# A change to a kernel

A Trainium2 kernel in raw Bass. Each change is traced through the code before it is run; then its result is given, and at the end why.

## The inputs

From the reference program:

~~~python
D_MODEL = 1024
BATCH = 1
SEQ = 1024
DEPTH = 1
DEC_BATCH = 1
DEC_SEQ = 32
PAST_LEN = 1024
CHUNK = 64
HA = 8
DKA = 128
DVA = 128
CONV_W = 4
QK_A = HA * DKA
VA = HA * DVA
C_CONV = 2 * QK_A + VA
HB = 8
DHB = 64
WB = HB * DHB
BAND_CHUNKS = 8
BAND_PAST = BAND_CHUNKS * CHUNK
REL_MIN = -(CHUNK - 1)
REL_MAX = 128
N_REL = REL_MAX - REL_MIN + 1
O_Z = C_CONV
O_B = O_Z + VA
O_A = O_B + HA
O_QKV_B = O_A + HA
O_GATE = O_QKV_B + 3 * WB
N_IN = O_GATE + 2 * D_MODEL
N_GROUPS = 4
EXP_PER_GROUP = 4
N_EXPERTS = N_GROUPS * EXP_PER_GROUP
D_EXPERT = 256
TOP_K = 2
ALPHA = (2 * DEPTH) ** 0.25
BETA_INIT = (8 * DEPTH) ** -0.25
LN_EPS = 1e-5
RMS_EPS = 1e-6
kernel_name = 'hybrid_streaming_encoder_step'
~~~

The reference program's inputs, by name, type and shape:

~~~text
x_prompt: float32 [1, 1024, 1024]
x_sample: float32 [1, 32, 1024]
c_prompt: float32 [1, 1024]
c_sample: float32 [1, 1024]
state_conv_a: float32 [1, 1, 3, 3072]
state_gdn: float32 [1, 1, 8, 128, 128]
cache_k_b: float32 [1, 1, 512, 8, 64]
cache_v_b: float32 [1, 1, 512, 8, 64]
ln_in_g: float32 [1024]
ln_in_b: float32 [1024]
w_mod: float32 [1, 1024, 6144]
b_mod: float32 [1, 6144]
w_in: float32 [1, 1024, 7696]
conv_w: float32 [1, 4, 3072]
a_log: float32 [1, 8]
dt_bias: float32 [1, 8]
gdn_norm_w: float32 [1, 128]
rel_bias: float32 [1, 8, 192]
w_up_a: float32 [1, 1024, 1024]
w_up_b: float32 [1, 512, 1024]
w_out: float32 [1, 1024, 1024]
ln1_g: float32 [1, 1024]
ln1_b: float32 [1, 1024]
w_rg: float32 [1, 1024, 4]
b_rg: float32 [1, 4]
w_re: float32 [1, 1024, 16]
b_re: float32 [1, 16]
w_gate_e: float32 [1, 16, 1024, 256]
w_up_e: float32 [1, 16, 1024, 256]
w_down_e: float32 [1, 16, 256, 1024]
ln2_g: float32 [1, 1024]
ln2_b: float32 [1, 1024]
~~~

## The kernel

This version passes the check below. Parts that the changes do not touch are left out, as marked.

~~~python
from contextlib import ExitStack
import numpy as np
import concourse.bass as bass
from concourse import mybir
F32 = mybir.dt.float32
F32R = mybir.dt.float32r
ALU = mybir.AluOpType
ACT = mybir.ActivationFunctionType
AX = mybir.AxisListType
P = 128
D = 1024
KD = D // P
PR = 1024
SR = 32
ROWS = PR + SR
TILES = PR // P + 1
PAD = TILES * P
NJ = 3
NW = ROWS // NJ
# ... lines 20 to 28 left out
DHB = 64
PAIRS = HB // 2
# ... lines 31 to 37 left out
MAXCH = 32
TCH = MAXCH + 4
RING = 4
TAB_E, TAB_S, TAB_END, TAB_N = 0, TCH, 2 * TCH, 2 * TCH + NE
# ... lines 42 to 53 left out
    def __init__(self, eng, sem, base=0):
        self.eng, self.sem, self.base, self.n = eng, sem, base, 0
# ... lines 56 to 63 left out
def flat2(ap):
    return ap.rearrange("p a b -> p (a b)")
# ... lines 66 to 69 left out
    def h(self, k, lo, hi):
        return [m[:, k, lo:hi] for m in self.hT]
# ... lines 72 to 85 left out
def sb(nc, ctx, name, shape, dtype=F32):
    return ctx.enter_context(nc.sbuf_tensor(name, shape, dtype))
def plain(ap):
    return ap.bitcast(F32)
def split_matmul(pe, out, lhsT, rhs, start, stop):
    (lh, ll), (rh, rl) = lhsT, rhs
    pe.matmul(out, lh, rh, start=start, stop=False)
    pe.matmul(out, lh, rl, start=False, stop=False)
    return pe.matmul(out, ll, rh, start=False, stop=stop)
# ... lines 95 to 100 left out
def phase_entry(nc, c):
# ... lines 102 to 104 left out
    LANE = P // GROUPS
    WM = 3
    BA = 2 * HA
# ... lines 108 to 110 left out
    with ExitStack() as ctx:
# ... lines 112 to 123 left out
        wba2 = [sb(nc, ctx, f"wba_{n}", [P, KD, BA], F32R) for n in ("high", "low")]
# ... lines 125 to 130 left out
        psm = ctx.enter_context(nc.psum_tensor("psm", [P, HALF], F32))
# ... lines 132 to 134 left out
        w_in = [c.sem(f"m_w{i}") for i in range(WM)]
# ... lines 136 to 138 left out
        c_in, id_in, small, lanes_zero, silu_done, nega_done, m_step, m_taken, b_ready, b_taken = (
            c.sem("n_" + n) for n in ("cin", "idin", "small", "lanes", "silu", "nega", "mstep", "mtaken", "bready", "btaken"))
# ... lines 141 to 143 left out
        dchain, eps_set, ba_T, g_raw, g_high, g_split = (
            c.sem("n_" + n) for n in ("chain", "eps", "baT", "graw", "ghigh", "gsplit"))
# ... lines 146 to 206 left out
                def high(w):
                    act.wait_ge(g_raw, 16 * (w + 1))
                    act.activation(c.w2[w][0][:, :, :], c.wraw[:, :, :], ACT.Copy).then_inc(g_high, 1)
# ... lines 210 to 239 left out
                def modulation(k):
                    pe.wait_ge(w_in[k % WM], 16 * (k // WM + 1))
                    for j in range(GROUPS):
                        mm = pe.matmul(psm[j * LANE:(j + 1) * LANE, :], lanes[:, k, :], wm[k % WM][:, j, :],
                                       start=(k == 0), stop=(k == KD - 1))
                    mm.then_inc(m_step, 1)
# ... lines 246 to 333 left out
def phase_deltanet(nc, c):
    d = c.d
    G3 = 3
    NGRP = TILES // G3
# ... lines 338 to 343 left out
    QB, KB, VB, ZB = range(4)
# ... lines 345 to 354 left out
    c.ahead = NEXT % 2
# ... lines 356 to 369 left out
        lo, hi = min(per * n, total), min(per * (n + 1), total)
# ... lines 371 to 378 left out
    use, count = {}, [0] * NGRP
# ... lines 380 to 389 left out
    with ExitStack() as ctx:
        def buf(name, shape):
            return sb(nc, ctx, name, shape)
        wraw, w2 = c.wraw, c.w2
# ... lines 394 to 403 left out
        HALVES = (slice(0, HB2), slice(HB2, P))
# ... lines 405 to 426 left out
        bank = [ctx.enter_context(nc.psum_tensor(f"bk{i}", [P, 512], F32)) for i in range(8)]
# ... lines 428 to 463 left out
        with nc.Block() as block:
# ... lines 465 to 469 left out
                def weights(w):
                    if w > EARLY:
                        weights_split(sp, w - 1)
                    head, b = jobs[w] if w < NEXT else (HA + 1, VB)
                    sp.dma_start(wraw[:, :, :], d["w_gdn"][head, b] if head < HA else d["w_att"][head - HA, b]).then_inc(s["w_raw"], 16)
# ... lines 475 to 513 left out
                def high(w):
                    if w > NEXT:
                        return
                    act.wait_ge(s["w_raw"], 16 * (w - EARLY + 1))
                    if w >= 2:
                        act.wait_ge(s["pj_ready"], NJ * (w - 1))
                    act.activation(w2[w % 2][0][:, :, :], wraw[:, :, :], ACT.Copy).then_inc(s["w_high"], 1)
# ... lines 521 to 687 left out
                def low(w):
                    if w > NEXT:
                        return
                    pool.wait_ge(s["w_high"], w - EARLY + 1)
                    hi, lo = w2[w % 2]
                    pool.tensor_tensor(lo[:, :, :], wraw[:, :, :], plain(hi[:, :, :]), ALU.subtract).then_inc(s["w_split"], 1)
# ... lines 694 to 713 left out
            def _(pe):
# ... lines 715 to 762 left out
                def norms(a):
                    pe.wait_ge(s["sq"], a + 1)
                    pe.wait_ge(free[1], use[a, "SQ", 1])
                    for t in range(TILES):
                        for rows in HALVES:
                            mm = pe.matmul(stg[1][rows, t:t + 1], tl(sqq, t)[:, rows], c.consts[:, C_ONE, 0:1], start=True, stop=True)
# ... lines 769 to 832 left out
                for i, m in enumerate((C_CUM, C_BLK, C_CH0, C_CH1)):
                    mm = pe.matmul(stg[0][:, i * TILES * HA:(i + 1) * TILES * HA], c.consts[:, m, :],
# ... lines 835 to 879 left out
            def _(dve):
# ... lines 881 to 910 left out
                def low(w):
                    dve.wait_ge(s["w_high"], w - EARLY + 1)
                    hi, lo = w2[w % 2]
                    dve.tensor_tensor(lo[:, :, :], wraw[:, :, :], plain(hi[:, :, :]), ALU.subtract).then_inc(s["w_split_v"], 1)
# ... lines 915 to 993 left out
                def second(h, a, name):
# ... lines 995 to 1048 left out
                    if name == "T_O":
                        dve.wait_ge(s["pj_taken"], 2 + NJ * (jobs.index((h, ZB)) + 1))
                        for g in range(NGRP):
                            src = take_from(dve, h, "T_O", g)
                            lo, hi = g * W3, min((g + 1) * W3, ROWS)
# ... lines 1054 to 1127 left out
def phase_attention(nc, c):
# ... lines 1129 to 1134 left out
    with ExitStack() as ctx:
        def buf(name, shape, dtype=F32):
            return sb(nc, ctx, name, shape, dtype)
        w = [buf(f"wa{i}", [P, KD, P]) for i in range(2)] + [c.wraw]
        w2 = [c.w2[1 - c.ahead], [buf(f"wa1_{n}", [P, KD, P], F32R) for n in ("high", "low")], c.w2[c.ahead]]
        qT = [c.raw[0], buf("qT1", [P, PAD])]
        kT = [c.raw[1], buf("kT1", [P, ROWS])]
        vT = c.raw[2]
# ... lines 1143 to 1148 left out
        yb = [buf(f"yb{i}", [P, ROWS]) for i in range(2)]
# ... lines 1150 to 1152 left out
        spare = [buf(f"spare{i}", [P, D]) for i in range(4)]
        sc = [ctx.enter_context(nc.psum_tensor(f"sc{i}", [P, 1024], F32)) for i in range(2)]
        pst = ctx.enter_context(nc.psum_tensor("pst", [P, 1024], F32))
        psy = ctx.enter_context(nc.psum_tensor("psy", [P, 512], F32))
        pj = ctx.enter_context(nc.psum_tensor("pja", [P, 512], F32))
# ... lines 1158 to 1167 stand in the diff
        def keys(t):
            if t == TILES - 1:
                return 0, KT, NKS
            first = max(0, t - KT + 1)
            return first, t - first + 1, (t - first + 1) * P
        def bcol(t):
            return 0 if t == TILES - 1 else (KT - keys(t)[1]) * P
        def unit(p, t, e):
            return 2 * (TILES * p + t) + e + 1
# ... lines 1177 to 1180 left out
        def job(p, o, j):
            return 3 * NJ * (p - 1) + NJ * o + j + 1
        with nc.Block() as block:
            @block.sync
            def _(sp):
                def weights(p):
                    for o, b in enumerate(ORDER):
                        if p == 1 and o == 0:
                            continue
                        if p > 1 and split(p - 1, o) > 0:
                            sp.wait_ge(s["w_split"], split(p - 1, o))
                        sp.dma_start(w[b][:, :, :], d["w_att"][p, b]).then_inc(s[f"w{b}"], 16)
# ... lines 1193 to 1197 left out
                def cache(p):
                    if p > 0:
                        sp.wait_ge(s["y_ready"], tile(p - 1, TILES - 1))
                    sp.dma_start(kc[:, :], d["k_cache"][p]).then_inc(s["k_in"], 16)
                    sp.dma_start(vc[:, :, :], d["v_cache"][p]).then_inc(s["v_in"], 16)
                def outputs(p):
# ... lines 1204 to 1207 left out
                    sp.dma_start(d["kb_p"][p], kT[i][:, PR - BAND:PR]).then_inc(s["kv_out"], 16)
                    sp.dma_start(d["kb_s"][p], kT[i][:, PR:ROWS]).then_inc(s["kv_out"], 16)
# ... lines 1210 to 1212 left out
                def modulation(i):
                    m, k, half = 1 + i // (2 * KD), i // 2 % KD, i % 2
                    if i >= RM:
                        sp.wait_ge(s["m_step"], (i - RM) // 2 + 1)
                    sp.dma_start(ring[i % RM].rearrange("p (n c) -> p n c", n=2),
                                 d["w_mod"][4 * m + 2 * half:4 * m + 2 * half + 2, :, k, :].rearrange("n p c -> p n c")).then_inc(wm_in[i % RM], 16)
                def gate_rows(m):
                    out = d["gate_rows"].rearrange("(g s k) c -> g s (k c)", g=4, s=2)
                    sp.wait_ge(s["m_taken"], 2 * m)
                    for g, sec in enumerate(ROW_SECTIONS):
                        for n in (2 * sec, 2 * sec + 1):
                            if n // 4 == m:
                                lo = n % 4 * 32
                                sp.dma_start(out[g][:, n % 2 * 512:n % 2 * 512 + 512], mod[lo:lo + 2, m - 1, :]).then_inc(s["rows_out"], 16)
                rows = d["b_mod"].rearrange("(m j c) -> j m c", m=3, j=4)
                sp.wait_ge(s["bm_zero"], 1)
                for j in range(4):
                    sp.dma_start(mod[32 * j:32 * j + 2, :, :], rows[j, 1:3].unsqueeze(0).to_broadcast([2, 2, 512])).then_inc(s["bm_in"], 16)
                sp.wait_ge(c.toep, 16 * HB)
                tables(0)
                weights(1)
                cache(0)
                for p in range(PAIRS):
                    if p == PAIRS - 1:
                        sp.wait_ge(s["sc_ready"], tile(p - 1, TILES - 1))
                        modulation(len(early))
                        sp.wait_ge(s["kv_out"], 64 * p)
# ... lines 1240 to 1248 stand in the diff
                        sp.wait_ge(s["w_split"], split(PAIRS - 1, 2))
                        sp.dma_start(c.wraw[:, :, :], d["w_gates"][0, 0]).then_inc(s["g_in"], 16)
                        for i in range(len(early)):
                            modulation(i)
                    if p + 2 < PAIRS:
                        weights(p + 2)
                    if p + 1 < PAIRS:
                        cache(p + 1)
                    else:
                        for i in range(RM, 2 * MSTEPS):
                            modulation(i)
                        for m in (1, 2):
                            gate_rows(m)
                    sp.wait_ge(s["y_taken"], tile(p, TILES - 1))
# ... lines 1263 to 1267 left out
            def _(act):
                def high(p, o):
                    b = ORDER[o]
                    if p == 1 and o == 0:
                        return
                    act.wait_ge(s[f"w{b}"], 16 * (p if o > 0 else p - 1))
                    if p > 1:
                        act.wait_ge(s["pj_ready"], job(p - 1, o, NJ - 1))
                    act.activation(w2[b][0][:, :, :], w[b][:, :, :], ACT.Copy).then_inc(s["w_high"], 1)
                def take(p, o, j):
                    act.wait_ge(s["pj_ready"], job(p, o, j))
                    dst = (qT[p % 2], kT[p % 2], vT)[ORDER[o]]
                    if ORDER[o] == 2:
                        act.wait_ge(s["vt_ready"], NJ * p)
# ... lines 1282 to 1286 left out
                    act.activation(dst[:, j * NW:(j + 1) * NW], pj[:, 0:NW], ACT.Copy).then_inc(s["pj_taken"], 1)
                def take_v(p, j):
                    act.wait_ge(s["vt_ready"], NJ * p + j + 1)
                    if p >= 2:
                        act.wait_ge(s["y_ready"], tile(p - 2, TILES - 1))
# ... lines 1292 to 1299 left out
                def soft(p, t, e):
                    nk = keys(t)[2]
                    act.wait_ge(s["x_ready"], unit(p, t, e))
                    if tile(p, t) > 2:
                        act.wait_ge(s["pt_ready"], unit(p, t, e) - 4)
                    act.activation(pr[tile(p, t) % 2][e][:, 0:nk], x[e][:, 0:nk], ACT.Exp, scale=SCALE, bias=num[:, e, 1:2],
                                   accum_out=num[:, e, 2:3]).then_inc(s["p_ready"], 1)
                def turned(p, t, e):
                    n = keys(t)[1]
                    act.wait_ge(s["pt_ready"], unit(p, t, e))
                    if t > 0 or p > 0:
                        act.wait_ge(s["y_ready"], tile(p, t) - 1)
# ... lines 1312 to 1314 left out
                        act.activation(pt[e][0:SR, BAND:W], pst[0:SR, BAND:W], ACT.Copy)
                        a = act.activation(pt[e][:, 0:BAND], pst[:, 0:BAND], ACT.Copy)
                    a.then_inc(s["pt_taken"], 1)
                for j in range(NJ):
                    take_v(0, j)
# ... lines 1320 to 1329 stand in the diff
                            soft(p, i, 0)
                            soft(p, i, 1)
                        if 1 <= i <= TILES:
                            turned(p, i - 1, 0)
                            turned(p, i - 1, 1)
                        if p + 1 < PAIRS and i < TILES:
# ... lines 1336 to 1341 stand in the diff
            @block.tensor
            def _(pe):
                def product(p, o, j, out):
                    b = ORDER[o]
                    if j == 0 and (p > 1 or o > 0):
                        pe.wait_ge(s["w_split"], split(p, o))
                    n = job(p, o, j)
                    if n > 1:
                        pe.wait_ge(s["pj_taken"], n - 1)
                    for k in range(KD):
                        mm = split_matmul(pe, out[:, 0:NW], [m[:, k, :] for m in w2[b]],
                                          c.h(k, j * NW, (j + 1) * NW), start=(k == 0), stop=(k == KD - 1))
                        if k == KD - 1:
                            mm.then_inc(s["pj_ready"], 1)
                        yield
                def products(p):
                    for o in range(3):
                        for j in range(NJ):
                            yield from product(p, o, j, pj)
                def turn_v(p, j):
                    if j == 0 and p > 0:
                        pe.wait_ge(s["pj_taken"], job(p, 0, NJ - 1))
# ... lines 1364 to 1369 left out
                    tr.then_inc(s["vt_ready"], 1)
                def scores(p, t):
                    if t == 0 and p == 0:
                        pe.wait_ge(s["qz"], 1)
# ... lines 1374 to 1381 left out
                    for a, b in cuts:
                        for e in range(2):
                            lo, hi = e * DHB, e * DHB + DHB
# ... lines 1385 to 1388 left out
                            mm = pe.matmul(sc[e][:, a:b], qT[p % 2][lo:hi, t * P:(t + 1) * P], rhs, start=True, stop=True)
# ... lines 1390 to 1399 left out
                def values(p, t, vjobs):
                    first, n, _ = keys(t)
                    pe.wait_ge(s["pt_taken"], unit(p, t, 1))
                    if t > 0 or p > 0:
                        pe.wait_ge(s["y_taken"], tile(p, t) - 1)
# ... lines 1405 to 1407 left out
                    for k in range(n):
                        m = SR if t == TILES - 1 and k == n - 1 else P
                        for e in range(2):
# ... lines 1411 to 1415 left out
                            mm = pe.matmul(psy[cols, 0:P], lhsT, pt[e][0:m, k * P:(k + 1) * P],
                                           start=(k == 0), stop=(k == n - 1))
                    mm.then_inc(s["y_ready"], 1)
                for j in range(NJ):
                    turn_v(0, j)
                def modulation():
                    pe.wait_ge(s["pj_taken"], job(PAIRS - 1, 2, NJ - 1))
                    for i in range(MSTEPS):
                        k = i % KD
                        for half in range(2):
                            n = 2 * i + half
                            pe.wait_ge(wm_in[n % RM], 16 * (n // RM + 1))
                        if i == KD:
                            pe.wait_ge(s["m_taken"], 2)
                        for j in range(4):
                            mm = pe.matmul(pj[32 * j:32 * j + 32, :], c.sc[:, k, :],
# ... lines 1432 to 1437 stand in the diff
                        for _ in range(n):
                            next(fill, None)
                    for i in range(TILES + 2):
                        if i < TILES:
                            scores(p, i)
                        vjob = p + 1 < PAIRS and NJ <= i < 2 * NJ
                        if vjob:
                            pe.wait_ge(s["y_taken"], tile(p, i - 3))
                            turn_v(p + 1, i - NJ)
                        last = p == PAIRS - 1
                        step(0 if last else FILL)
# ... lines 1449 to 1460 stand in the diff
                dve.memset(mod[:, :, :], 0.0).then_inc(s["bm_zero"], 1)
                dve.memset(qT[0][:, ROWS:PAD], 0.0)
                dve.memset(qT[1][:, ROWS:PAD], 0.0).then_inc(s["qz"], 1)
                def soft(st, p, t, e):
                    nk, b0 = keys(t)[2], bcol(t)
                    if unit(p, t, e) > 2:
                        dve.wait_ge(s["p_ready"], unit(p, t, e) - 2)
                    dve.wait_ge(s["sc_ready"], tile(p, t))
                    dve.memset(waits[:, :], 0.0)
                    st.link(dve.tensor_tensor_reduce(x[e][:, 0:nk], sc[e][:, 0:nk], bias[:, e, b0:b0 + nk],
                                                     1.0, -3.0e38, ALU.add, ALU.max, num[:, e, 0:1]))
                    dve.tensor_scalar(num[:, e, 1:2], num[:, e, 0:1], -SCALE, None, ALU.mult).then_inc(s["x_ready"], 1)
                def norm(st, p, t, e):
                    nk = keys(t)[2]
                    dve.wait_ge(s["p_ready"], unit(p, t, e))
# ... lines 1476 to 1478 left out
                def out(p, t):
                    r = rows_of(t)
                    dve.wait_ge(s["y_ready"], tile(p, t))
                    if p >= 2 and t == 0:
                        dve.wait_ge(s["yb_out"], 16 * (p - 1))
                    dve.tensor_copy(yb[p % 2][:, t * P:t * P + r], psy[:, 0:r]).then_inc(s["y_taken"], 1)
                def take_mod(m):
                    if m == 0:
                        dve.wait_ge(s["bm_in"], 64)
                    dve.wait_ge(s["m_step"], KD * (m + 1))
                    for h in range(2):
                        lo, sec = 64 * h, 2 * (m + 1) + h
                        dve.scalar_tensor_tensor(out=mod[lo:lo + 64, m, :], in0=pj[lo:lo + 64, :], scalar=1.0 if sec in (2, 4, 5) else 0.0,
                                                 in1=mod[lo:lo + 64, m, :], op0=ALU.add, op1=ALU.add).then_inc(s["m_taken"], 1)
                def low(p, o):
                    b = ORDER[o]
                    dve.wait_ge(s["w_high"], split(p, o))
                    if p > 1:
                        dve.wait_ge(s["pj_ready"], job(p - 1, o, NJ - 1))
                    dve.tensor_tensor(w2[b][1][:, :, :], w[b][:, :, :], plain(w2[b][0][:, :, :]),
                                      ALU.subtract).then_inc(s["w_split"], 1)
                for p in range(PAIRS):
                    st = Chain(dve, s["chain"], PER * p)
# ... lines 1502 to 1505 left out
                    for e in range(2):
                        st.mark(dve.memset(bias[CH:P, e, 0:CH], -1e30))
                        st.mark(dve.memset(bias[0:CH, e, W - CH:W], -1e30))
                    st.wait()
# ... lines 1510 to 1520 stand in the diff
                            norm(st, p, i, 0)
                            norm(st, p, i, 1)
                        if i >= 2:
                            out(p, i - 2)
                        if p == 0 and i in (0, 1):
                            low(1, i + 1)
                        if p + 2 < PAIRS and i in (NJ, 2 * NJ, 3 * NJ):
                            low(p + 2, i // NJ - 1)
# ... lines 1529 to 1531 left out
def phase_merge(nc, c):
    d = c.d
    RAW_Y, RG, RU = 2, 4, 4
    GATES = 2 * KD
    JOBS = GATES + 2 * KD
    B0, A0 = GATES, GATES + KD
    NY = PAIRS + HA
    def depth(j):
        return PAIRS if B0 <= j < A0 else KD
    with ExitStack() as ctx:
        raw = [c.wraw, sb(nc, ctx, "wx1", [P, KD, P])]
        w2 = [c.w2[c.ahead], c.w2[1 - c.ahead]]
        yraw = [sb(nc, ctx, f"y_raw{i}", [P, ROWS]) for i in range(RAW_Y)]
        yb2 = [nc.alloc_sbuf_tensor_at(f"yb_{n}", [P, PAIRS, ROWS], F32R, offset=c.wo_at + i * PAIRS * ROWS * 4)
               for i, n in enumerate(("high", "low"))]
        gate = [c.mixT, sb(nc, ctx, "gate_b", [P, KD, ROWS])]
        psg = [ctx.enter_context(nc.psum_tensor(f"pg{i}", [P, 512], F32)) for i in range(RG)]
        psu = [ctx.enter_context(nc.psum_tensor(f"pu{i}", [P, 512], F32)) for i in range(RU)]
        w_in = [[c.sem(f"x_w{i}{h}") for h in range(2)] for i in range(2)]
        y_in = [c.sem(f"x_y{i}") for i in range(RAW_Y)]
        w_high, w_split, y_high, y_split, g_ready, g_taken, u_ready, u_taken, mixed = (c.sem("x_" + n) for n in (
            "whigh", "wsplit", "yhigh", "ysplit", "g", "gtaken", "u", "utaken", "mixed"))
        def source(j):
            if j < B0:
                return d["w_gates"][j // 2, j % 2]
            return d["w_up_b"][j - B0] if j < A0 else d["w_up_a"][j - A0]
        def half(j, h):
            return slice(h * depth(j) // 2, (h + 1) * depth(j) // 2)
        def y_parts(i):
            return [m[:, i, :] for m in yb2] if i < PAIRS else [m[:, i - PAIRS, :] for m in c.hT]
        def cols(n):
            return slice(n * NW, (n + 1) * NW)
        def y_after(j):
            if 2 <= j < 2 + PAIRS:
                return [j - 2]
            if B0 <= j < A0:
                return [PAIRS + j - B0]
            return []
        with nc.Block() as block:
# ... lines 1571 to 1578 stand in the diff
                    if i >= RAW_Y:
# ... lines 1580 to 1590 stand in the diff
                sp.wait_ge(u_ready, NJ * KD)
                for k in range(0, KD, 2):
                    sp.dma_start(c.wo[:, k:k + 2, :], d["w_out"][:, k:k + 2, :]).then_inc(c.wo_in, 16)
            @block.gpsimd
            def _(pool):
                c.retire(pool)
            @block.tensor
            def _(pe):
# ... lines 1599 to 1606 stand in the diff
                                yield n
# ... lines 1608 to 1614 stand in the diff
                            pe.wait_ge(g_taken, NJ * j + n - RG + 1)
                        next(step).then_inc(g_ready, 1)
                for j in range(B0, JOBS):
                    ys = yb2 if j < A0 else c.hT
                    first = NJ * (j - B0)
                    step = product(j, {B0: 0, A0: PAIRS}, lambda n: psu[(first + n) % RU], lambda k, n: [m[:, k, cols(n)] for m in ys])
                    for n in step:
                        if first + n >= RU:
                            pe.wait_ge(u_taken, first + n - RU + 1)
                        next(step).then_inc(u_ready, 1)
# ... lines 1625 to 1644 stand in the diff
                    for i in y_after(j):
                        act.wait_ge(y_in[i % RAW_Y], 16 * (i // RAW_Y + 1))
                        act.activation(y_parts(i)[0], yraw[i % RAW_Y][:, :], ACT.Copy).then_inc(y_high, 1)
            @block.vector
            def _(dve):
                def low(j):
# ... lines 1651 to 1660 stand in the diff
                    if j >= B0:
                        q = 1 if j < A0 else 0
                        row = (j - B0) % KD
                        for n in range(NJ):
                            use, g = NJ * (j - B0) + n, gate[q][:, row, cols(n)]
                            dve.wait_ge(u_ready, use + 1)
                            dve.tensor_tensor(g, psu[use % RU][:, 0:NW], g, ALU.mult).then_inc(u_taken, 1)
                            if q == 0:
                                dve.wait_ge(u_taken, use + 1)
                                dve.tensor_tensor(g, g, gate[1][:, row, cols(n)], ALU.add).then_inc(mixed, 1)
                    if j + 2 < JOBS:
                        low(j + 2)
                    for i in y_after(j):
                        hi, lo = y_parts(i)
                        dve.wait_ge(y_high, i + 1)
                        dve.tensor_tensor(lo, yraw[i % RAW_Y][:, :], plain(hi), ALU.subtract).then_inc(y_split, 1)
                dve.wait_ge(mixed, NJ * KD)
def phase_residual(nc, c):
    d = c.d
    NR = NG + NE
    GRP = P // 4
    SEQ = [TILES - 1] + list(range(TILES - 1))
    LAST = TILES - 1
    QW = D // 4
    with ExitStack() as ctx:
# ... lines 1686 to 1688 left out
        mix2 = [[sb(nc, ctx, f"mix{i}_{n}", [P, KD, P], F32R) for n in ("high", "low")] for i in range(2)]
# ... lines 1690 to 1703 left out
        psy = [ctx.enter_context(nc.psum_tensor(f"py{i}", [P, 1024], F32)) for i in range(2)]
        pst = ctx.enter_context(nc.psum_tensor("pt_x1", [P, KD, P], F32))
        psr = ctx.enter_context(nc.psum_tensor("p_rt", [P, 512], F32))
        psg = ctx.enter_context(nc.psum_tensor("p_g", [P, 512], F32))
# ... lines 1708 to 1710 left out
        gts_in, s_done, ys_in, g_ready, g_taken = (c.sem("r_" + n) for n in ("gts", "sdone", "ysin", "gready", "gtaken"))
        l1_in, r_in, y_ready, var_ready, std_ready, x1_ready, h2_ready, xT, ha, chain, rt, res, init, h_part, x_part = (
# ... lines 1713 to 1718 left out
        with nc.Block() as block:
            @block.sync
            def _(sp):
# ... lines 1722 to 1727 left out
                def gates(g):
                    sp.dma_start(gt[:, g, 0, :], rows[g, 0].partition_broadcast(P)).then_inc(gt_in[g], 16)
# ... lines 1730 to 1750 left out
            def _(pe):
                def sample():
                    pe.wait_ge(c.wo_in, 16 * KD // 2)
                    for k in range(KD):
                        for q in range(4):
                            mm = pe.matmul(flat2(pst[:, :, :])[q * GRP:(q + 1) * GRP, 0:QW], c.mixT[:, k, PR:ROWS],
# ... lines 1757 to 1768 left out
                def route(i):
# ... lines 1770 to 1775 left out
                    for k in range(KD):
                        q = k % 4
                        mm = pe.matmul(psg[q * GRP:(q + 1) * GRP, i % 2 * P:i % 2 * P + r], wr[:, k, :], h2T[i % 2][:, k, 0:r],
# ... lines 1779 to 1787 left out
                for i in range(1, TILES):
# ... lines 1789 to 1794 left out
                    if i == 1:
                        for k in range(KD):
                            pe.wait_ge(wo_low, k + 1)
                            for h in range(2):
                                mm = product(k, h)
                        mm.then_inc(y_ready, 2)
                    else:
                        for h in range(2):
                            for k in range(KD):
                                mm = product(k, h)
# ... lines 1805 to 1862 left out
            def _(dve):
                st = Chain(dve, chain)
                def mix_down(i):
# ... lines 1866 to 1868 left out
                    high, low = mix2[i % 2]
# ... lines 1870 to 1956 left out
def dispatch(nc, c, psc, pso):
# ... lines 1958 to 1968 left out
    sel, before = (buf(n, [P, TILES + 1, NE]) for n in ("sel", "before"))
# ... lines 1970 to 1975 left out
    low = buf("low", [P, 2, TILES], mybir.dt.int32)
# ... lines 1977 to 1985 left out
    chain, e_in, e_out, sel_ready, sum_ready, cnt_ready, small, spots, rows_T, cell, picked = (
# ... lines 1987 to 2001 left out
    def counts_and_rows(pe):
# ... lines 2003 to 2007 left out
        for j in range(2):
            pe.wait_ge(spots, j + 1)
            for t in range(TILES):
                r = rows_of(t)
                for half in (slice(0, P // 2), slice(P // 2, P)):
                    mm = pe.matmul(pso[half, 0:2 * TCH], spot[0:r, j, t, half], flat2(payload[0:r, j, t, :, :]),
# ... lines 2014 to 2129 left out
def phase_experts(nc, c):
    d = c.d
    KS, PIECE = 6, 2
    PIECES = KS // PIECE
    with ExitStack() as ctx:
# ... lines 2135 to 2138 left out
        xs = [[sb(nc, ctx, f"xs{i}_{n}", [P, KS, P], F32R) for n in ("high", "low")] for i in range(2)]
        ws = [[sb(nc, ctx, f"ws{i}_{n}", [P, KS, 2 * DE], F32R) for n in ("high", "low")] for i in range(2)]
# ... lines 2141 to 2153 left out
        all_out, summed, neg_made, squared, var_ready, std_ready, norm, y_ready, y_out, chain, eps_set = (c.sem("f_" + n) for n in (
            "allout", "sum", "neg", "sq", "var", "std", "norm", "y", "yout", "chain", "eps"))
        psT = ctx.enter_context(nc.psum_tensor("psT", [P, KD, P], F32))
        psU = [ctx.enter_context(nc.psum_tensor(f"psU{i}", [P, 512], F32)) for i in range(2)]
        psA = ctx.enter_context(nc.psum_tensor("psA", [P, 512], F32))
        psD = ctx.enter_context(nc.psum_tensor("psD", [P, 1024], F32))
        first_loads, first_gathers, counts_and_rows, exponents, route = dispatch(nc, c, psD[:, 0:512], psD[:, 512:1024])
        tabled, routed = c.sem("e_tabled"), c.sem("e_routed")
        g_in, idx_ready, pdone, o_out = c.g_in, c.idx_ready, c.pool_done, [c.sem(f"e_o{i}") for i in range(2)]
        (w_high, w_low, xT, xTa, xTd, up, sgd, a, aTt, aTs, dn, od, experts_ready, init, gt_in, gt_made, picked, mixed, dest_ready) = (
            c.sem("e_" + n) for n in ("whigh", "wlow", "xT", "xTa", "xTd", "up", "sg", "a", "aT", "aTs", "dn", "od",
                                      "ready", "init", "gtin", "gtmade", "picked", "mixed", "dest"))
# ... lines 2166 to 2169 left out
        def walk(eng, split, turn, first, turn2, second, lead=lambda: None):
# ... lines 2171 to 2195 left out
        with nc.Block() as block:
            @block.sync
            def _(sp):
# ... lines 2199 to 2215 left out
                with sp.Fori(1, NE // RING) as m:
                    for e in range(RING):
                        last = sp.value_load(c.table[0:1, bass.ds(RING * m + (e - RING + TAB_END), 1)], min_val=0, max_val=MAXCH)
# ... lines 2219 to 2273 left out
            def _(pe):
# ... lines 2275 to 2283 left out
                def first(n, b):
# ... lines 2285 to 2294 left out
                    for i in range(KS, KD):
                        mm = pe.matmul(psU[b][:, :], xgT[b][:, i - KS, :], c.wgu[:, bass.ds(place, 1), i, :].rearrange("p a c -> p (a c)"),
# ... lines 2297 to 2304 left out
                def second(n, b, k):
# ... lines 2306 to 2308 left out
                    for h in range(2):
                        for i in range(DE // P):
                            mm = pe.matmul(psD[:, h * 512:(h + 1) * 512], aT[b][:, i, :],
# ... lines 2312 to 2359 left out
            def _(dve):
# ... lines 2361 to 2367 left out
                def index(n, b):
                    dve.wait_ge(xT, n + 1)
                    dve.tensor_copy(idx[b][:, :], c.rows[:, bass.ds(n, 1)]).then_inc(idx_ready, 1)
# ... lines 2371 to 2373 left out
                def gates():
                    dve.wait_ge(gt_in, 32)
                    dve.tensor_scalar(flat2(gt[:, :, :]), flat2(gt[:, :, :]), 1.0 / ALPHA, None, ALU.mult).then_inc(gt_made, 1)
                    dve.wait_ge(gt_made, 1)
                    dve.tensor_tensor(gt[:, 1, :], gt[:, 1, :], gt[:, 0, :], ALU.subtract).then_inc(gt_made, 1)
                    dve.wait_ge(gt_made, 2)
                def turn(n, b, k):
                    dve.wait_ge(xTa, n + 2)
                    high, low = xs[b]
                    dve.tensor_tensor(low[:, :, :], psT[:, 0:KS, :], plain(high[:, :, :]), ALU.subtract).then_inc(xTd, 1)
                    index(n + 2, b)
                def split(n, b):
                    place = dve.value_load(c.table[0:1, bass.ds(n + TAB_S, 1)], min_val=0, max_val=RING - 1)
                    high, low = ws[b]
# ... lines 2388 to 2453 left out
def layout(i):
    a = {k: np.asarray(v) for k, v in i.items()}
    w_in = a["w_in"][0]
# ... lines 2457 to 2490 left out
OUTPUTS = {"gdn_p": (HA, P, P), "gdn_s": (HA, P, P), "tail": (P, HA, 3, 6), "kb_p": (PAIRS, P, BAND),
           "kb_s": (PAIRS, P, SR), "vb_p": (PAIRS, P, BAND // P, P), "vb_s": (PAIRS, SR, P), "y": (ROWS, D)}
def build(nc, d):
    with ExitStack() as ctx:
# ... lines 2495 to 2500 left out
        c.rows, c.weights, c.second, c.dest = (sb(nc, ctx, n, [P, TCH]) for n in (
            "slot_row_cols", "slot_weights", "slot_second", "slot_dest"))
        c.table = ctx.enter_context(nc.sbuf_tensor("table", [1, NTAB], mybir.dt.int32))
        c.toep = ctx.enter_context(nc.semaphore("toep"))
        with ExitStack() as mixers, ExitStack() as inputs:
            c.hT_at = (nc.sbuf_base + 31) // 32 * 32
            c.hT = [sb(nc, inputs, f"hT_{n}", [P, KD, ROWS], F32R) for n in ("high", "low")]
            c.wraw = sb(nc, inputs, "wraw", [P, KD, P])
            c.w2 = [[sb(nc, inputs, f"w{i}_{n}", [P, KD, P], F32R) for n in ("high", "low")] for i in range(2)]
            with ExitStack() as part, ExitStack() as mid:
                c.tok = sb(nc, part, "tok", [P, HA, NQ, TILES])
                c.tail = sb(nc, part, "tail", [P, HA, 3, 6])
                c.sc = sb(nc, part, "silu_lanes", [P, KD, P // 4])
                with ExitStack() as first:
                    c.ba = sb(nc, first, "ba", [P, TILES, 2 * HA])
# ... lines 2516 to 2521 stand in the diff
            mixers.enter_context(nc.sbuf_tensor("wo_room", [P, 2 * PAIRS, ROWS], F32, side="right"))
            c.wo_at = nc.sbuf_top
            c.wo = nc.alloc_sbuf_tensor_at("wo_raw", [P, KD, D], F32, offset=c.wo_at)
            c.wo_in = ctx.enter_context(nc.semaphore("wo_in"))
# ... lines 2526 to 2528 left out
        c.lng2, c.lnb2 = (sb(nc, ctx, n, [P, D]) for n in ("l2g", "l2b"))
        c.ln_in = ctx.enter_context(nc.semaphore("l2_in"))
        with ExitStack() as part:
            c.wgu_at = (nc.sbuf_base + 31) // 32 * 32
            c.wgu = sb(nc, part, "wgu", [P, RING, KD, 2 * DE])
            c.wdn = sb(nc, part, "wdn", [P, RING, DE // P, D])
            c.w_in = [ctx.enter_context(nc.semaphore(f"w_in{i}")) for i in range(RING)]
            c.xg = [sb(nc, part, f"xg{i}", [P, D]) for i in range(2)]
            c.idx = [part.enter_context(nc.sbuf_tensor(f"idx{i}", [P, 1], mybir.dt.int32)) for i in range(2)]
            c.waits = sb(nc, part, "wait_cell", [P, 3])
            c.g_in = [ctx.enter_context(nc.semaphore(f"g_in{i}")) for i in range(2)]
            c.idx_ready, c.pool_done = (ctx.enter_context(nc.semaphore(n)) for n in ("idx_ready", "pool_done"))
# ... lines 2541 to 2562 left out
~~~

## The check

Each version is built for the chip and then run in the instruction-level simulator with its race detector on. The run must end, and the outputs must be finite and agree with the reference within bounds. A version can fail by a data race, a semaphore race, a deadlock, NaN or inf, wrong values, a read of memory that it has not written, or a refusal by the build. The simulator fills memory that was never written with NaN and refuses most reads of bytes that still belong to an earlier tile.

## Change 1, to the kernel above

~~~diff
--- before.py
+++ after.py
@@ -1158,10 +1158,13 @@
         s = {n: c.sem("a_" + n) for n in (
             "w0", "w1", "w2", "w_high", "w_split", "bias_in", "bias", "k_in", "v_in", "yb_out", "kv_out",
             "pj_ready", "pj_taken", "vt_ready", "vt_taken", "sc_ready", "x_ready", "p_ready", "p_norm", "pt_ready",
-            "pt_taken", "y_ready", "y_taken", "chain", "qz", "bm_in", "bm_zero", "g_in", "g_high", "m_step",
+            "pt_taken", "y_ready", "y_taken", "chain", "qz", "bm_in", "bm_zero", "g_in", "g_high", "g_split", "g_ready", "m_step",
             "m_taken", "rows_out")}
         early = [flat2(w[b][:, :, :]) for b in range(2)] + [spare[i][:, :] for i in range(4)]
-        ring = early + [m[:, 0:D] for m in (qT[0], kT[0], flat2(v[0][:, :, :]), vT)]
+        ring = early + [m[:, 0:D] for m in (qT[0], kT[0], flat2(v[0][:, :, :]))]
+        gate_bank = [sc[0][:, 0:512], sc[0][:, 512:1024], sc[1][:, 0:512]]
+        GATE_AT = (2, TILES + 1)
+        c.first_gate = nc.alloc_sbuf_tensor_at("gate_first", [P, ROWS], F32, offset=c.vT_at)
         RM, MSTEPS = len(ring), 2 * KD
         wm_in = [c.sem(f"a_wm{i}") for i in range(RM)]
         STEPS = {1: 2, 2: 1, 3: 2, 4: 1, 5: 2, 6: 1, 7: 2, 8: 1, 9: 2, 10: 2}
@@ -1240,9 +1243,10 @@
                         modulation(len(early) + 1)
                         sp.wait_ge(s["y_ready"], tile(p - 1, TILES - 1))
                         modulation(len(early) + 2)
-                        sp.wait_ge(s["vt_ready"], NJ * PAIRS)
-                        modulation(len(early) + 3)
                     outputs(p)
+                    if p == PAIRS - 1:
+                        sp.wait_ge(s["g_split"], 1)
+                        sp.dma_start(c.wraw[:, :, :], d["w_gates"][0, 1]).then_inc(s["g_in"], 16)
                     if p + 1 < PAIRS:
                         tables(p + 1)
                     if p + 2 == PAIRS:
@@ -1320,10 +1324,11 @@
                     high(1, j)
                 for p in range(PAIRS):
                     for i in range(TILES + 2):
-                        if p == PAIRS - 1 and i == TILES + 1:
-                            act.wait_ge(s["g_in"], 16)
-                            act.wait_ge(s["pj_ready"], job(p, 0, NJ - 1))
-                            act.activation(c.w2[c.ahead][0][:, :, :], c.wraw[:, :, :], ACT.Copy).then_inc(s["g_high"], 1)
+                        if p == PAIRS - 1 and i in GATE_AT:
+                            g = GATE_AT.index(i)
+                            act.wait_ge(s["g_in"], 16 * g + 16)
+                            act.wait_ge(s["pj_ready"], job(p, g, NJ - 1))
+                            act.activation(c.w2[c.ahead ^ g][0][:, :, :], c.wraw[:, :, :], ACT.Copy).then_inc(s["g_high"], 1)
                         if p + 1 < PAIRS and NJ <= i < 2 * NJ:
                             take_v(p + 1, i - NJ)
                         if i < TILES:
@@ -1336,6 +1341,9 @@
                             take(p + 1, i // NJ, i % NJ)
                             if p + 2 < PAIRS and i % NJ == NJ - 1:
                                 high(p + 2, i // NJ)
+                for n in range(NJ):
+                    act.wait_ge(s["g_ready"], n + 1)
+                    act.activation(c.first_gate[:, n * NW:(n + 1) * NW], gate_bank[n][:, 0:NW], ACT.Copy)
             @block.gpsimd
             def _(pool):
                 c.retire(pool)
@@ -1432,6 +1440,20 @@
                                            ring[(2 * i + j // 2) % RM][:, j % 2 * 512:j % 2 * 512 + 512], start=(k == 0), stop=(k == KD - 1))
                         mm.then_inc(s["m_step"], 1)
                         yield
+                def gates():
+                    pe.wait_ge(s["x_ready"], unit(PAIRS - 1, TILES - 1, 1))
+                    pe.wait_ge(s["g_split"], 1)
+                    for n in range(NJ):
+                        for k in range(KD):
+                            mm = split_matmul(pe, gate_bank[n][:, 0:NW], [m[:, k, :] for m in c.w2[c.ahead]],
+                                              c.h(k, n * NW, (n + 1) * NW), start=(k == 0), stop=(k == KD - 1))
+                            if k == KD - 1:
+                                mm.then_inc(s["g_ready"], 1)
+                            yield
+                gate = gates()
+                def gate_steps(count):
+                    for _ in range(count):
+                        next(gate, None)
                 for p in range(PAIRS):
                     fill = products(p + 1) if p + 1 < PAIRS else modulation()
                     def step(n):
@@ -1449,12 +1471,19 @@
                         if i >= 2:
                             values(p, i - 2, NJ * (p + 1) + (i - NJ + 1 if vjob else NJ if p + 1 < PAIRS and i >= 2 * NJ else 0))
                         step(min(1, STEPS.get(i, 0)) if last else FILL)
+                        if last and i >= TILES:
+                            gate_steps(1)
                         if 1 <= i <= TILES:
                             turn(p, i - 1, 0)
                         step(max(0, STEPS.get(i, 0) - 1) if last else FILL)
+                        if last and i == TILES:
+                            gate_steps(2)
                         if 1 <= i <= TILES:
                             turn(p, i - 1, 1)
                         step(0 if last else FILL)
+                        if last and i == TILES:
+                            gate_steps(2)
+                gate_steps(NJ * KD)
             @block.vector
             def _(dve):
                 PER = 4 + 4 * TILES
@@ -1510,11 +1539,12 @@
                     for i in range(TILES + 2):
                         if p == PAIRS - 1 and i == 6:
                             take_mod(0)
-                        if p == PAIRS - 1 and i == TILES + 1:
-                            hi, lo = c.w2[c.ahead]
-                            dve.wait_ge(s["g_high"], 1)
-                            dve.wait_ge(s["pj_ready"], job(p, 0, NJ - 1))
-                            dve.tensor_tensor(lo[:, :, :], c.wraw[:, :, :], plain(hi[:, :, :]), ALU.subtract)
+                        if p == PAIRS - 1 and i in GATE_AT:
+                            g = GATE_AT.index(i)
+                            hi, lo = c.w2[c.ahead ^ g]
+                            dve.wait_ge(s["g_high"], g + 1)
+                            dve.wait_ge(s["pj_ready"], job(p, g, NJ - 1))
+                            dve.tensor_tensor(lo[:, :, :], c.wraw[:, :, :], plain(hi[:, :, :]), ALU.subtract).then_inc(s["g_split"], 1)
                         if i < TILES:
                             soft(st, p, i, 0)
                             soft(st, p, i, 1)
@@ -1571,8 +1601,8 @@
             @block.sync
             def _(sp):
                 def weights(j):
-                    if j > 2:
-                        sp.wait_ge(w_split, 2 * (j - 2))
+                    if j > 3:
+                        sp.wait_ge(w_split, 2 * (j - 3))
                     for h in range(2):
                         sp.dma_start(raw[j % 2][:, half(j, h), :], source(j)[:, half(j, h), :]).then_inc(w_in[j % 2][h], 16)
                 def y_rows(i):
@@ -1580,11 +1610,13 @@
                         sp.wait_ge(y_split, i - RAW_Y + 1)
                     src = d["yb"][i] if i < PAIRS else d["ya"][i - PAIRS]
                     sp.dma_start(yraw[i % RAW_Y][:, :], src).then_inc(y_in[i % RAW_Y], 16)
-                weights(1)
                 for i in range(RAW_Y):
+                    if i == 2:
+                        weights(2)
                     y_rows(i)
                 for j in range(2, JOBS):
-                    weights(j)
+                    if j > 2:
+                        weights(j)
                     for i in y_after(j - 2):
                         if i + RAW_Y < NY:
                             y_rows(i + RAW_Y)
@@ -1599,8 +1631,8 @@
                 def product(j, lead, out, rhs):
                     for n in range(NJ):
                         for k in range(depth(j)):
-                            if n == 0 and j > 0 and k in (0, depth(j) // 2):
-                                pe.wait_ge(w_split, 2 * (j - 1) + 1 + k // (depth(j) // 2))
+                            if n == 0 and j > 1 and k in (0, depth(j) // 2):
+                                pe.wait_ge(w_split, 2 * (j - 2) + 1 + k // (depth(j) // 2))
                             if n == 0 and j in lead:
                                 pe.wait_ge(y_split, lead[j] + k + 1)
                             if k == 0:
@@ -1608,7 +1640,7 @@
                             mm = split_matmul(pe, out(n)[:, 0:NW], [m[:, k, :] for m in w2[j % 2]], rhs(k, n),
                                               start=(k == 0), stop=(k == depth(j) - 1))
                         yield mm
-                for j in range(B0):
+                for j in range(1, B0):
                     step = product(j, {}, lambda n: psg[(NJ * j + n) % RG], lambda k, n: c.h(k, n * NW, (n + 1) * NW))
                     for n in step:
                         if NJ * j + n >= RG:
@@ -1625,20 +1657,20 @@
             def free(eng, j):
                 if j >= B0:
                     eng.wait_ge(u_ready, NJ * (j - B0 + 1))
-                elif j >= 0:
-                    eng.wait_ge(g_ready, NJ * (j + 1))
+                elif j > 0:
+                    eng.wait_ge(g_ready, NJ * j)
             @block.scalar
             def _(act):
                 def high(j):
                     free(act, j - 2)
                     for h in range(2):
-                        act.wait_ge(w_in[j % 2][h], 16 * ((j + 1) // 2))
+                        act.wait_ge(w_in[j % 2][h], 16 * (j // 2))
                         act.activation(w2[j % 2][0][:, half(j, h), :], raw[j % 2][:, half(j, h), :], ACT.Copy).then_inc(w_high, 1)
-                high(1)
+                act.activation(gate[0][:, 0, :], c.first_gate[:, :], ACT.Sigmoid).then_inc(g_taken, NJ)
                 for j in range(JOBS):
-                    if j < B0:
+                    if 0 < j < B0:
                         for n in range(NJ):
-                            act.wait_ge(g_ready, NJ * j + n + 1)
+                            act.wait_ge(g_ready, NJ * (j - 1) + n + 1)
                             act.activation(gate[j % 2][:, j // 2, cols(n)], psg[(NJ * j + n) % RG][:, 0:NW], ACT.Sigmoid).then_inc(g_taken, 1)
                     if j + 2 < JOBS:
                         high(j + 2)
@@ -1651,10 +1683,9 @@
                     free(dve, j - 2)
                     hi, lo = w2[j % 2]
                     for h in range(2):
-                        dve.wait_ge(w_high, 2 * (j - 1) + h + 1)
+                        dve.wait_ge(w_high, 2 * (j - 2) + h + 1)
                         dve.tensor_tensor(lo[:, half(j, h), :], raw[j % 2][:, half(j, h), :], plain(hi[:, half(j, h), :]),
                                           ALU.subtract).then_inc(w_split, 1)
-                low(1)
                 for j in range(JOBS):
                     if j == B0:
                         dve.wait_ge(g_taken, NJ * B0)
@@ -2516,6 +2547,7 @@
                     c.run(phase_entry)
                     c.raw = [mid.enter_context(nc.sbuf_tensor(f"raw{i}", [P, PAD if i == 0 else RAW], F32, side="right"))
                              for i in range(3)]
+                    c.vT_at = nc.sbuf_top
                     c.run(phase_deltanet)
                 c.run(phase_attention)
             c.mixT = mixers.enter_context(nc.sbuf_tensor("mixT", [P, KD, ROWS], F32, side="right"))
~~~

### Trace

1. The hunks, in order.
 - Attention setup: adds semaphores `g_split` and `g_ready`, drops `vT` from `ring` (10 slots to 9), and adds `gate_bank` over `sc`, `GATE_AT = (2, 10)` with TILES = 9, and `c.first_gate` at `c.vT_at`.
 - Attention sync: `modulation(9)` leaves the early set; a second load of `c.wraw` with `w_gates[0, 1]` follows `g_split >= 1`.
 - Attention scalar: two gate splits, at i = 2 and 10, and three closing copies from `gate_bank` to `first_gate`.
 - Attention tensor: generator `gates()`, 24 steps, and its call sites.
 - Attention vector: two low parts, each incrementing `g_split`.
 - Merge sync: `weights(1)` is removed, `weights(2)` moves inside the `RAW_Y` loop, and the wait is re-based to j > 3.
 - Merge tensor, `free`, scalar, vector: products start at j = 1, counts are re-based, and gate 0 comes from `first_gate`.
 - Build: `c.vT_at = nc.sbuf_top`.

2. Ring of 9. Slots are w[0], w[1], four spares, qT[0], kT[0], v[0]. Load 9 reuses slot 0 and waits `m_step >= (9-9)//2+1 = 1`, which is the step that read loads 0 and 1. Load 31 waits for (31-9)//2+1 = 12, the step with halves 22 and 23; half 22 is the one that held slot 4. PE waits `wm_in[n % RM]` for 16*(n//9+1): n = 9 gives 32 on slot 0. The counts agree.

3. Can the new sync wait on `g_split` stall the ring? Load 9 is issued after it. PE needs n = 9 in its fifth modulation step, at i = 3 (STEPS 1:2, 2:1, 3:2). DVE reaches its first gate part at i = 2, before `soft` of tile 2, and needs `g_high` 1. ACT needs `g_in >= 16`, whose DMA was issued during p = 2, and `job(3,0,2)`, long finished. Nothing there needs PE's i = 3. The printed lines give no cycle; the waits at the head of `outputs` are left out.

4. `c.wraw` and its semaphore. The first load follows `w_split >= split(3,2)`. The second follows `g_split >= 1`, which DVE raises after reading `wraw`; DVE had waited for `g_high` 1, so ACT's read is over too. `g_in` runs 16, then 32, and the first was already waited on. The second split writes `c.w2[ahead ^ 1]`, while `gates()` reads `c.w2[ahead]`, so these are separate tensors.

5. PSUM for the early gate. Banks are both halves of `sc[0]` and the first half of `sc[1]`. `gates()` waits for `x_ready` of unit(3, 8, 1), raised by the DVE operation that follows both reads of `sc`. The last scores are issued at i = 8 and the first gate step at i = 9. Each group has its own bank, with start at k = 0 and stop at k = 7. ACT copies bank n after `g_ready >= n+1` while PE writes another bank. The Trainium skill's PSUM page forbids two engines in one bank and quadrant at once; here they are kept apart.

6. `first_gate` bytes. `sbuf_top` is taken right after raw[2] is placed on the right side, so it names `vT`. The last reader of `vT` is `turn_v(3, j)`, and ACT has waited on `vt_ready` in `take_v(3, j)`. After the mid stack closes, `mixT` (33792 bytes a partition) is placed over that area. If both start at the same top, raw[2] lies near rows 4 to 6, while the first Sigmoid writes row 0; rows 4 and up are written later by ACT, behind waits on `g_ready` that PE raises only after waiting for that Sigmoid's `g_taken`. No clobber is seen.

7. Merge counts, taking the loads as issued. j = 2 would give `w_in[0]` = 16 against 16*(2//2) = 16; j = 3 gives `w_in[1]` = 16 against 16; j = 4 gives 32. `w_high` for j = 2 is awaited at 1 and 2, `w_split` likewise. PE at j = 1 starts unguarded on `c.w2[1-ahead]`, filled with `w_gates[0, 1]` in attention. `g_taken` starts at 3: for j = 1, n = 1 the wait is 1, and for j = 2, n = 1 it is 4, the reader of bank 3. The total is 3 + 15*3 = 48 = NJ*B0. `free(15)` waits 45, the PE total. All fit.

8. Is load 2 really issued? The new lines are `for i in range(RAW_Y): if i == 2: weights(2)` followed by `y_rows(i)`. The phase begins `RAW_Y, RG, RU = 2, 4, 4`, and no hunk alters it; `yraw` has two buffers. The loop therefore runs i = 0 and i = 1 only, and the test is never true.

9. The next loop is `for j in range(2, JOBS): if j > 2: weights(j)`. At j = 2 the call is skipped. Thus no DMA for job 2 exists anywhere: `raw[0]` gets nothing and `w_in[0][0]` stays at 0.

10. Following the sync queue: at j = 3, `weights(3)` has no wait and fills `raw[1]`, so `w_in[1]` = 16. At j = 4, `weights(4)` first executes `sp.wait_ge(w_split, 2 * (4 - 3))`, value 2. This would be the first load to increment `w_in[0]`.

11. Following ACT: the Sigmoid of `first_gate` runs, j = 0 has no gate copies, then `high(2)`: `free(act, 0)` waits for nothing, then `act.wait_ge(w_in[0][0], 16 * 1)`. The value is 0 and only `weights(4)` could raise it. DVE at j = 0 is in `low(2)` at `w_high >= 1`, which only ACT can give. `w_split` stays 0, so SP never passes its wait for 2.

12. The cycle is SP on `w_split`, DVE on `w_high`, ACT on `w_in[0][0]`, back to SP. PE finishes products for j = 1 (its `g_taken` waits of 1 and 2 are met by the increment of 3) and then stops at `w_split >= 1` for j = 2. No other queue raises these semaphores.

13. Weighing. The attention part, with its reused `wraw`, `sc` banks and `vT` bytes, shows no earlier fault in the printed lines. The merge phase loses job 2's weight load on every schedule, since a build-time loop never reaches i = 2. The expected result is that the run stops in `phase_merge` with SP, ACT, DVE and PE all waiting, before any wrong number could be compared.

Verdict before the run: it deadlocks (chance of passing: 2 in 100).

### Result

The version deadlocked.

~~~text
DeadlockException: Deadlock detected!
simulate(): machine quiescent with 12 timeline(s) still parked — deadlock:
  Core 0: DVE waits for ACT, ACT waits for SP, SP waits for DVE.
  The program has branches, so an instruction said to be still to come may never run.
  Core 0: DVE is stuck at I-15891 (TensorTensor, kernel.py:1687): x_whigh (Sem102) is 0 and must be >= 1. ACT I-15626 (Activation, kernel.py:1668) would add 1, but ACT is stuck at it; 59 more instructions would add to it.
  Core 0: ACT is stuck at I-15626 (Activation, kernel.py:1668): x_w00 (Sem251) is 0 and must be >= 16. SP I-13363 (DMACopy, kernel.py:1607) would add 16, but SP is stuck at it; 13 more instructions would add to it.
  Core 0: SP is stuck at I-13363 (DMACopy, kernel.py:1607): x_wsplit (Sem103) is 0 and must be >= 2. DVE I-15891 (TensorTens
~~~

## Trying a fix

Steps 8 to 12 found it: `RAW_Y` is 2, so `weights(2)` is never reached. The message agrees: DVE has x_whigh 0 against 1, ACT x_w00 0 against 16, SP x_wsplit 0 against 2; its text breaks off in the SP line. The repair must issue job 2's load after the two row loads.

~~~diff
--- before.py
+++ after.py
@@ -1612,10 +1612,7 @@
                     sp.dma_start(yraw[i % RAW_Y][:, :], src).then_inc(y_in[i % RAW_Y], 16)
                 for i in range(RAW_Y):
-                    if i == 2:
-                        weights(2)
                     y_rows(i)
                 for j in range(2, JOBS):
-                    if j > 2:
-                        weights(j)
+                    weights(j)
                     for i in y_after(j - 2):
                         if i + RAW_Y < NY:
~~~

Job 2's load now precedes job 3's, and neither waits, so `w_in[0]` reaches 16, ACT and DVE split job 2, and `w_split` reaches the 2 that `weights(4)` needs. The re-based counts stay consistent up to `B0`. No space is added. The remaining risk is what the deadlock hid: `first_gate` under `mixT`, whose address rests partly on left-out sizes, and the phase boundary that must order the last attention splits. Both look sound, so a pass is likely. Chance of passing: 91 in 100.

The patched version passed the check.

The run confirms that with job 2 loaded the merge phase ends and the outputs agree; the patched version was not run on a chip. The patch cures the fault, adds no wait and gives up no part of the change. The try's "must issue job 2's load after the two row loads" is too strong: `weights(2)` shares no buffer or semaphore with `y_rows(0)` and `y_rows(1)`, so a call ahead of that loop would also do.

## Why change 1 failed

The deciding rule comes from the code: these weight loads share the in-order sync queue, so each job's load has to stand there before any load that waits for that job's split. In the kernel before the change, `weights(j)` ran for every j from 2, after an unconditional `weights(1)`. A chip (not run) would hang too, since its engines wait on the same semaphores; the Trainium skill's page on debugging hangs names unsatisfiable waits as a cause.

The trace in hindsight. Steps 8 and 9 decided it, and they hold. Steps 10 to 12 name the same three waits, values and order as the message. Step 6 rested on left-out lines, the size `RAW` and the allocator's placement, and said "If both start at the same top". Step 3 left the waits in `outputs` open. The failing run reached the merge phase, so attention did not stall. The patched version keeps the new attention lines, the 9-slot ring, the re-based counts and `first_gate`. Its pass settles those doubts for the simulator only.

To carry over. When a prefetch is moved under an index test inside a short loop and skipped in the main loop, put the loop bound's value into the test and confirm that each load is issued exactly once.
